# A change to a kernel

A Trainium2 kernel in raw Bass. Each change is traced through the code before it is run; then its result is given, and at the end why.

## The inputs

From the reference program:

~~~python
D_MODEL = 2048
BATCH = 1
SEQ = 128
DEPTH = 1
DEC_BATCH = 1
DEC_SEQ = 256
PAST_LEN = 128
GRID_W = 64
D_MIX = D_MODEL
D_A = D_MIX // 2
D_B = D_MIX - D_A
HEAD_A = 64
H_A = D_A // HEAD_A
CHUNK = 128
H_B = 8
HEAD_B = D_B // H_B
LORA_W = 64
LORA_A = 64
N_SHIFT = 4 * D_A + 2 * LORA_W + 2 * LORA_A
P_IN = N_SHIFT + 2 * D_B
PK_HEADS = 8
D_KEY = 256
HALF_KEY = D_KEY // 2
N_KEYS = 128
N_EXPERTS = N_KEYS * N_KEYS
TOPK = 16
TOKEN_BLOCK = 128
EPS = 1e-6
GN_EPS = 64e-5
kernel_name = "hybrid_rwkv7_chunkgmlp_peer_diffusion_step"
F32 = jnp.float32
_drawn_inputs = setup_inputs
def setup_inputs(seed: int = 0) -> dict:
    key = jax.random.key(seed)
    ks = jax.random.split(key, 40)
    nrm = lambda i, shape, s: jax.random.normal(ks[i], shape, F32) * s
    D = D_MODEL
    return {
        'x_prompt': nrm(0, (BATCH, SEQ, D), 1.0),
        'x_sample': nrm(1, (DEC_BATCH, DEC_SEQ, D), 1.0),
        'c': nrm(2, (DEC_BATCH, D), 1.0),
        'state_fwd': nrm(3, (DEC_BATCH, DEPTH, H_A, HEAD_A, HEAD_A), 0.5),
        'state_bwd': nrm(4, (DEC_BATCH, DEPTH, H_A, HEAD_A, HEAD_A), 0.5),
        'c_ctx': nrm(5, (D,), 1.0),
        'w_ada': nrm(6, (DEPTH, D, 6 * D), 0.5 * D ** -0.5),
        'b_ada': nrm(7, (DEPTH, 6 * D), 0.02),
        'g_pre1': 1.0 + nrm(8, (DEPTH, D), 0.02),
        'g_post1': 1.0 + nrm(9, (DEPTH, D), 0.02),
        'g_pre2': 1.0 + nrm(10, (DEPTH, D), 0.02),
        'g_post2': 1.0 + nrm(11, (DEPTH, D), 0.02),
        'w_in': nrm(12, (DEPTH, D, P_IN), D ** -0.5),
        'mu_shift': jax.random.uniform(ks[13], (DEPTH, N_SHIFT), F32),
        'w0': nrm(14, (DEPTH, 2, D_A), 0.5),
        'w2': nrm(15, (DEPTH, 2, LORA_W, D_A), 0.1),
        'a0': nrm(16, (DEPTH, 2, D_A), 0.3),
        'a2': nrm(17, (DEPTH, 2, LORA_A, D_A), 0.5 * LORA_A ** -0.5),
        'k_k': 0.85 + nrm(18, (DEPTH, D_A), 0.05),
        'k_a': 1.0 + nrm(19, (DEPTH, D_A), 0.05),
        'r_k': nrm(20, (DEPTH, H_A, HEAD_A), 0.1),
        'ln_x_w': 1.0 + nrm(21, (DEPTH, D_A), 0.02),
        'ln_x_b': nrm(22, (DEPTH, D_A), 0.02),
        'ln_v_w': 1.0 + nrm(23, (DEPTH, D_B), 0.02),
        'ln_v_b': nrm(24, (DEPTH, D_B), 0.02),
        'w_s': nrm(25, (DEPTH, H_B, CHUNK, CHUNK), CHUNK ** -0.5),
        'b_s': 1.0 + nrm(26, (DEPTH, H_B, CHUNK), 0.02),
        'w_out': nrm(27, (DEPTH, D_MIX, D), D_MIX ** -0.5),
        'w_query': nrm(28, (DEPTH, D, PK_HEADS * D_KEY), D ** -0.5),
        'sub_keys': nrm(29, (DEPTH, 2, PK_HEADS, N_KEYS, HALF_KEY), HALF_KEY ** -0.5),
        'expert_u': nrm(30, (DEPTH, N_EXPERTS, D), D ** -0.5),
        'expert_v': nrm(31, (DEPTH, N_EXPERTS, D), D ** -0.5),
    }
def setup_inputs(seed=0):
    import zlib
    import numpy as np
    out = dict(_drawn_inputs(seed))
    spreads = {}
    factors = {'state_fwd': 4.32,
     'state_bwd': 3.625,
     'g_post2': 8.0,
     'ln_x_w': 3.137,
     'ln_x_b': 3.403,
     'ln_v_w': 3.161,
     'ln_v_b': 3.412,
     'b_s': 3.206}
    for name, (base, spread) in spreads.items():
        noise = np.random.default_rng([zlib.crc32(name.encode()), seed]).standard_normal(out[name].shape)
        drawn = base * np.exp(spread * noise) if base else spread * noise
        out[name] = jnp.asarray(drawn.astype(out[name].dtype))
    for name, factor in factors.items():
        out[name] = (out[name] * factor).astype(out[name].dtype)
    return out
~~~

## The kernel

This version passes the check below. Parts that the changes do not touch are left out, as marked.

~~~python
from contextlib import ExitStack
import numpy as np
import concourse.bass as bass
from concourse import mybir
F32 = mybir.dt.float32
F32R = mybir.dt.float32r
U32 = mybir.dt.uint32
I32 = mybir.dt.int32
ALU = mybir.AluOpType
ACT = mybir.ActivationFunctionType
AX = mybir.AxisListType
P = 128
# ... lines 13 to 15 left out
T = CTX + LAT
TILES = T // P
# ... lines 18 to 20 left out
DB = D - DA
HEAD = 64
PAIRS = DA // P
NSHIFT = (4 * DA + 256) // P
NIN = NSHIFT + 2 * DB // P
HB = DB // P
# ... lines 27 to 29 left out
SLOTS = PKH * TOPK
EXP_HALF = float(np.exp(-0.5))
EPS = 1e-6
GN_EPS = 64e-5
RING = 2
CREDIT = 8
NEG = -3.0e38
Z_R, Z_K, Z_V, Z_G, Z_LW, Z_LA, Z_U, Z_VG = 0, 8, 16, 24, 32, 33, 34, 42
# ... lines 38 to 63 left out
COLS = {}
# ... lines 65 to 68 left out
    COLS[_name] = (_n, _w)
    _n += _w
NCOLS = _n
class Tally:
    def __init__(self, sem, start=0):
        self.sem, self.v = sem, start
class Chain:
    def __init__(self, eng, tally, it=None, per=0):
        self.eng, self.t, self.it, self.per, self.n = eng, tally, it, per, 0
    def at(self, n):
        v = self.t.v + n
        return v if self.it is None else self.it * self.per + v
    def done(self, ins):
        ins.then_inc(self.t.sem, 1)
        self.n += 1
        return self.n
    def wait(self, n=None):
        self.eng.wait_ge(self.t.sem, self.at(self.n if n is None else n))
    def link(self, ins):
        self.done(ins)
        self.wait()
    def close(self, passes=1):
        assert self.it is None or self.n == self.per, (self.n, self.per)
        self.t.v += self.n * passes
        self.n = 0
class Signal:
    def __init__(self, tally, per):
        self.t, self.per, self.n = tally, per, 0
    def inc(self, ins):
        ins.then_inc(self.t.sem, 1)
        self.n += 1
        return self.n
    def wait(self, eng, it, n):
        assert 1 <= n <= self.per, (n, self.per)
        eng.wait_ge(self.t.sem, it * self.per + self.t.v + n)
    def close(self, passes):
        assert self.n % self.per == 0, (self.n, self.per)
        self.t.v += self.per * passes
        self.n = 0
def build_program(nc, x_t, c_t, cols_in, tables_in, spread_in, w_ada, w_in, w2a2, w_s, b_s, state_t, w_out, w_query,
                  keys_t, expert_u, expert_v, u_rows, y_out, state_out):
    ctx = ExitStack()
    def sem(name, start=0):
        return Tally(ctx.enter_context(nc.semaphore(name)), start)
    def sb(stack, name, shape, dt=F32):
        return stack.enter_context(nc.sbuf_tensor(name, shape, dt))
    with ctx:
        ps = ctx.enter_context(nc.psum_tensor("ps", [P, 8, 512], F32))
        x = sb(ctx, "x", [P, KD, T])
        cols = sb(ctx, "cols", [P, NCOLS])
# ... lines 119 to 123 left out
        def table(name):
            n = TABLE_NAMES.index(name)
            return tab[:, n, :] if n < NTAB else scan_tab[:, n - NTAB, :]
# ... lines 127 to 132 left out
        loads = sem("loads")
# ... lines 134 to 146 left out
        act_to_dve = sem("act_to_dve")
# ... lines 148 to 151 left out
        class Stream:
# ... lines 153 to 156 left out
            def split(self, it, n, before=0):
                m = len(self.lows)
                t = self.lows[n % m]
                return t.sem, it * (self.per // m) + (t.v + n // m + 1 - before // m)
            def first(self, sp, weights):
# ... lines 162 to 177 left out
            def low(self, eng, it, n, ops=nc.vector):
                hi, lo = self.parts[n % len(self.parts)]
                eng.wait_ge(hi_ready.sem, it * self.per + hi_ready.v + n + 1)
                ops.tensor_tensor(lo, self.raw[n % len(self.raw)], hi.bitcast(F32), ALU.subtract
                                  ).then_inc(self.lows[n % len(self.lows)].sem, 1)
            def product(self, pe, it, n, bank, input_block=None):
                hi, lo = self.parts[n % len(self.parts)]
                pe.wait_ge(*self.split(it, n))
                pe.wait_ge(bank_free.sem, it * self.per + bank_free.v + n + 1 - RING)
# ... lines 187 to 203 left out
            def two_drains(self, eng, parts, split, drains):
                first, both = parts[0] // RING, (parts[0] + parts[1]) // RING
                for start, end, drain in ((0, first, drains[0]), (first, both - 1, drains[1])):
# ... lines 207 to 250 left out
        class Modulate:
# ... lines 252 to 255 left out
            def vector(self, dve, split, scaled=False):
                dst = self.dst
                def low(k):
                    dve.wait_ge(act_to_dve.sem, act_to_dve.v + k + 1)
                    nc.vector.tensor_tensor(hlo[:, k, :], dst[:, k, :], hhi[:, k, :].bitcast(F32),
                                            ALU.subtract).then_inc(dve_to_pe.sem, 1)
                def context(k):
                    dve.wait_ge(dve_to_act.sem, dve_to_act.v + k + 1)
                    nc.vector.tensor_scalar(dst[:, k, 0:CTX], dst[:, k, 0:CTX], mod[:, self.scale_at + k, 0:1],
                                            mod[:, self.shift_at + k, 0:1], ALU.mult, ALU.add).then_inc(ctx_modulated.sem, 1)
# ... lines 266 to 277 left out
            def scalar(self, act, split, scaled=False):
                dst = self.dst
                ch = Chain(act, act_chain)
                for k in range(KD):
                    act.wait_ge(dve_to_act.sem, dve_to_act.v + k + 1)
                    ch.done(nc.scalar.activation(dst[:, k, CTX:T], dst[:, k, CTX:T], ACT.Identity,
                                                 bias=mod[:, self.shift_at + k, 1:2], scale=mod[:, self.scale_at + k, 1:2]))
                    ch.wait()
                    act.wait_ge(ctx_modulated.sem, ctx_modulated.v + k + 1)
                    nc.scalar.activation(hhi[:, k, :], dst[:, k, :], ACT.Copy).then_inc(act_to_dve.sem, 1)
# ... lines 288 to 294 left out
        with ExitStack() as s_scope, nc.Block() as block:
# ... lines 296 to 318 left out
            def _(sp):
# ... lines 320 to 322 left out
                for n in range(ADA_FRONT):
                    if n == 2:
                        sp.dma_start(cols[:, :], cols_in).then_inc(cols_in_.sem, 16)
# ... lines 326 to 330 left out
                sp.dma_start(scan_tab[:, :, :], tables_in[:, NTAB:]).then_inc(loads.sem, 16)
                st.load(sp, NIN, w_in, start=1)
                sp.wait_ge(loads.sem, 16)
# ... lines 334 to 365 left out
            def _(act):
# ... lines 367 to 374 left out
                for n in range(ADA_FRONT):
# ... lines 376 to 379 left out
                    if n == 3:
                        act.wait_ge(pe_to_act.sem, 1)
                        nc.scalar.activation(rstd[:, :], ps[:, 7, 0:T], ACT.Sqrt, bias=eps[:, 0:1]).then_inc(act_to_dve.sem, 1)
# ... lines 383 to 404 left out
            def _(dve):
# ... lines 406 to 417 left out
                dve.wait_ge(act_to_dve.sem, 1)
# ... lines 419 to 429 left out
                def drain_shift(it, u):
# ... lines 431 to 446 left out
                    nc.vector.scalar_tensor_tensor(out=zl, in0=near[:, CTX:T], scalar=mu1[:, 2, bass.ds(j, 1)], in1=zl,
                                                   op0=ALU.mult, op1=ALU.add).then_inc(shifted.sem, 1)
# ... lines 449 to 461 left out
        c32_ready, ada_kept = sem("c32_ready"), sem("ada_kept")
        g_scope = ExitStack()
# ... lines 464 to 472 stand in the diff
            vt = sb(c_scope, "vt", [P, RING, T])
            norm = sb(c_scope, "norm", [P, PAIRS, T])
            squared, squares_sum, root_ready, inverse_ready = sem("squared"), sem("squares_sum"), sem("root_ready"), sem("inverse_ready")
# ... lines 476 to 487 stand in the diff
            def _(pe):
                for j in range(HB):
                    last = pe.matmul(ps[:, 0, 0:T], table("mean_db"), vz[:, j, :], start=(j == 0), stop=(j == HB - 1))
# ... lines 491 to 500 left out
                pe.wait_ge(loads.sem, loads.v + 48)
# ... lines 502 to 509 left out
                def over_heads(j):
                    if j == 0:
                        pe.wait_ge(inverse_ready.sem, 1)
                    if j >= RING:
                        pe.wait_ge(heads_scaled.sem, j - RING + 1)
                    pe.matmul(ps[:, 6 + j % RING, 0:T], spread[:, j * P:(j + 1) * P], inv[:, :], start=True, stop=True
                              ).then_inc(inverse_spread.sem, 1)
                def mix(j):
# ... lines 518 to 538 stand in the diff
                    act.wait_ge(dve_to_act.sem, dve_to_act.v + c + 1)
# ... lines 540 to 543 left out
                nc.scalar.activation(rstd[:, :], ps[:, 1, 0:T], ACT.Sqrt, bias=eps[:, 0:1]).then_inc(act_to_dve.sem, 1)
                def affine(j):
# ... lines 546 to 548 left out
                    nc.scalar.activation(vn[:, j % RING, :], vz[:, j, :], ACT.Identity, bias=col("ln_v_b", j), scale=col("ln_v_w", j)
                                         ).then_inc(vn_ready.sem, 1)
                def copy(j):
                    act.wait_ge(vn_turned.sem, j + 1)
# ... lines 553 to 563 stand in the diff
                ch.done(nc.vector.tensor_scalar(ka1[:, :], col("k_a", 0, PAIRS), -1.0, 1.0, ALU.mult, ALU.add))
                dve.wait_ge(pe_to_dve.sem, pe_to_dve.v + 1)
                for c in range(HB // 2):
                    v2 = vz[:, 2 * c:2 * c + 2, :]
                    nc.vector.tensor_tensor(v2, v2, ps[:, 0:1, 0:T].to_broadcast([P, 2, T]), ALU.subtract).then_inc(dve_to_act.sem, 1)
# ... lines 569 to 571 left out
                dve.wait_ge(act_to_dve.sem, act_to_dve.v + 1)
                ch.link(nc.vector.reciprocal(rstd[:, :], rstd[:, :]))
                ch.close()
                def scale(j):
                    nc.vector.tensor_tensor(vz[:, j, :], vz[:, j, :], rstd[:, :], ALU.mult).then_inc(v_scaled.sem, 1)
                def key(j):
# ... lines 578 to 594 stand in the diff
            root_ready.v += 1
# ... lines 596 to 602 left out
            dve_to_act.v += HB // 2
            act_to_dve.v += 1
        with ExitStack() as d_scope, nc.Block() as block:
# ... lines 606 to 629 stand in the diff
            tn = free[:, 0]
            xl = z[:, Z_VG:Z_VG + HB, :].rearrange("p b t -> p (b t)").rearrange("p (n g a t) -> p n g a t", n=2, g=GR, a=TILES)
            tt = buf("tt", [P, GR, TILES, P])
            vtok = buf("vtok", [P, T])
# ... lines 634 to 639 left out
            ada_row = buf("ada_row", [P, P])
            PER_PAIR = (3 * KD * 2 - ADA_FRONT) // PAIRS
            ADA_SLOTS = [(1, 0), (1, 2), (2, 0), (2, 2), (3, 0), (3, 2), (4, 0), (5, 0)]
            TURN = [(0, 1, 2), (0, 2, 1)]
# ... lines 644 to 656 stand in the diff
            init_ready, init_ready_dve = signal("init_ready", 2), signal("init_ready_dve", 2)
            xl_reset = sem("xl_reset")
            turned, tn_ready = signal("tn_turned", GR), signal("tn_ready", GR)
            xs_, xm = signal("x_products", NL * GR), signal("x_masked", NL * GR)
# ... lines 661 to 666 left out
            state_sum = signal("state_sum", 2)
            state_out_ready = signal("state_out_ready", 4)
            y_sum = signal("y_sum", 1)
            every = [v_copied, gates_in, gates, centred, factors, multiplied, halves, operands, bonus_in,
# ... lines 671 to 681 stand in the diff
            def early(t, g, b):
# ... lines 683 to 690 left out
            def _(sp):
                def load_lora(it):
                    sp.dma_start(lora[:, :, :], w2a2[bass.ds(it, 1)].rearrange("o p a c -> (o p) a c")
                                 ).then_inc(lora_landed.sem, 16)
# ... lines 695 to 698 left out
                def one(it, front):
                    sp.dma_start(s_in[:, :, :], state_t[bass.ds(it, 1)].rearrange("o p a c -> (o p) a c")
                                 ).then_inc(state_landed.sem, 16)
                    if front:
                        gates_in.wait(sp, it, 4)
# ... lines 704 to 707 left out
                    sp.dma_start(state_out[bass.ds(it, 1)].rearrange("o p a c -> (o p) a c"), s_new[:, :, :]
                                 ).then_inc(stores.sem, 16)
# ... lines 710 to 716 stand in the diff
            @block.gpsimd
            def _(pool):
# ... lines 719 to 724 left out
                for it in range(PAIRS):
# ... lines 726 to 734 left out
                    for lv, b in enumerate(LEVELS):
                        for g in range(GR):
                            tt_products.wait(pool, it, lv * GR + g + 1)
                            nc.gpsimd.tensor_copy(early(whole(xl[:, lv % 2], g), g, b),
                                                  early(table("ident"), g, b).to_broadcast([P, TILES, HEAD // b, b])
                                                  ).then_inc(xl_reset.sem, 1)
                    bonus_used.wait(pool, it, 1)
                    nc.gpsimd.tensor_scalar(zb(Z_K, it), zb(Z_K, it), colr("ln_x_b", it), None, ALU.add)
# ... lines 743 to 760 stand in the diff
                    nc.scalar.activation(ada_row[:, :], ps[:, 7, 0:P], ACT.Copy).then_inc(ada_out.sem, 1)
# ... lines 762 to 766 left out
                def one(it, more):
# ... lines 768 to 773 left out
                    for g in range(GR):
                        turned.wait(act, it, g + 1)
                        tn_ready.inc(nc.scalar.activation(tn[:, g], tiled(ps[:, INIT_BANK[g], 0:T]), ACT.Copy))
# ... lines 777 to 783 stand in the diff
                            ada_copy(it, ADA_SLOTS.index((n // GR, g)))
                        tt_products.wait(act, it, n + 1)
# ... lines 786 to 795 stand in the diff
                            rhs_in.wait(act, it, 2 * n + d + 1)
                            rhs_ready.inc(nc.scalar.activation(rs[d][:, 0:w], ps[:, 0 + d, 0:P * w].rearrange("p (a h v) -> p a h v", a=w, h=2), ACT.Copy))
# ... lines 798 to 803 left out
                    if not more:
                        nc.scalar.activation(zb(Z_G, it), zb(Z_G, it), ACT.Sigmoid)
# ... lines 806 to 863 stand in the diff
                    for d in range(2):
                        halves.inc(nc.vector.tensor_copy(half[d][:, :], half_next[d][:, :]))
# ... lines 866 to 886 left out
                    def state_starts():
                        dve.wait_ge(state_landed.sem, it * 16 + 16)
# ... lines 889 to 899 left out
                    for lv, b in enumerate(LEVELS):
# ... lines 901 to 909 left out
                        for g in range(GR):
# ... lines 911 to 913 left out
                            tadds.inc(nc.vector.tensor_tensor(t, dense(ps[:, 2 + g % 2, 0:TILES * HEAD], b), t, ALU.add))
# ... lines 915 to 921 stand in the diff
                    for d in range(2):
# ... lines 923 to 928 left out
                        ch.link(nc.vector.tensor_tensor(stm[d][:, :], ps[:, 6 + d, P:2 * P], s0[d][:, 0, :], ALU.add))
                        starts.inc(nc.vector.scalar_tensor_tensor(out=s0[d][:, 1, :], in0=stm[d][:, :], scalar=half2[d][:, 0:1],
# ... lines 931 to 951 stand in the diff
                        pe.wait_ge(c32_ready.sem, 2)
                        if it < PAIRS - 1:
                            gates.wait(pe, it + 1, 4)
# ... lines 955 to 962 left out
                def one(it, more):
                    for d in range(2):
                        multiplied.wait(pe, it, 2 * d + 2)
# ... lines 966 to 970 left out
                    v_copied.wait(pe, it, 1)
# ... lines 972 to 974 left out
                    gates.wait(pe, it, 4)
# ... lines 976 to 991 left out
                    def turn_first(g):
# ... lines 993 to 998 left out
                        turned.inc(last)
                    toks_ready.wait(pe, it, 3)
                    turn_first(0)
# ... lines 1002 to 1009 stand in the diff
                            for d in range(2):
# ... lines 1011 to 1021 left out
                    def x_product(lv, g):
# ... lines 1023 to 1031 left out
                        xs_.inc(last)
                    turn_first(2)
                    turn_first(3)
# ... lines 1035 to 1042 stand in the diff
                            if g == 2 and (lv, g) in ADA_SLOTS:
                                ada(it, ADA_SLOTS.index((lv, g)))
# ... lines 1045 to 1069 left out
                        if lv == 0:
                            if more:
                                gates.wait(pe, it + 1, 4)
# ... lines 1073 to 1113 left out
                    solved_ready.wait(pe, it, 4)
                    state_out_ready.wait(pe, it, 4)
# ... lines 1116 to 1123 stand in the diff
            for sg_ in every:
                sg_.close(PAIRS)
# ... lines 1126 to 1129 left out
        def add_to_residual(branch, gate_at, squares=None, out=None):
# ... lines 1131 to 1134 left out
            with nc.Block() as block:
                @block.vector
                def _(dve):
                    ch = Chain(dve, dve_chain)
                    scaled = {}
                    def scale(k):
# ... lines 1141 to 1151 left out
                    if squares is not None:
                        dve.wait_ge(act_to_dve.sem, act_to_dve.v + 1)
                        ch.done(nc.vector.reciprocal(rstd[:, :], rstd[:, :]))
                    ch.close()
                if squares is not None:
                    @block.scalar
                    def _(act):
# ... lines 1159 to 1162 left out
                        nc.scalar.activation(rstd[:, :], ps[:, 7, 0:T], ACT.Sqrt, bias=eps[:, 0:1]).then_inc(act_to_dve.sem, 1)
# ... lines 1164 to 1190 left out
        with ExitStack() as n_scope, nc.Block() as block:
# ... lines 1192 to 1200 left out
            def _(sp):
                sp.dma_start(spread[:, :], spread_in).then_inc(loads.sem, 16)
                st.first(sp, w_out)
                sp.wait_ge(loads.sem, loads.v + 16)
                sp.dma_start(x[:, :, :], x_t).then_inc(loads.sem, 16)
                st.load(sp, KD, w_out, start=1)
                sp.wait_ge(loads.sem, loads.v + 32)
            @block.tensor
            def _(pe):
                for j in range(PAIRS):
                    pe.matmul(ps[:, j, 0:T], table("head_mean"), z[:, j, :], start=True, stop=True).then_inc(gn_mean.sem, 1)
# ... lines 1212 to 1216 left out
                pe.wait_ge(loads.sem, loads.v + 16)
# ... lines 1218 to 1238 left out
                pe.matmul(ps[:, 7, 0:T], table("mean_d"), square_sum, start=True, stop=True).then_inc(pe_to_act.sem, 1)
# ... lines 1240 to 1245 left out
            def _(act):
# ... lines 1247 to 1252 left out
                nc.scalar.activation(hhi[:, PAIRS:KD, :], z[:, Z_U:Z_U + HB, :], ACT.Copy).then_inc(y_high.sem, 1)
# ... lines 1254 to 1267 left out
                nc.scalar.activation(rstd[:, :], ps[:, 7, 0:T], ACT.Sqrt, bias=eps[:, 0:1]).then_inc(act_to_dve.sem, 1)
            @block.vector
            def _(dve):
                for j in range(PAIRS):
                    dve.wait_ge(gn_mean.sem, j + 1)
                    nc.vector.tensor_tensor(z[:, j, :], z[:, j, :], ps[:, j, 0:T], ALU.subtract).then_inc(gn_dev.sem, 1)
# ... lines 1274 to 1276 left out
                nc.vector.tensor_tensor(hlo[:, PAIRS:KD, :], z[:, Z_U:Z_U + HB, :], hhi[:, PAIRS:KD, :].bitcast(F32),
                                        ALU.subtract).then_inc(y_split.sem, 1)
                def scale(j):
                    dve.wait_ge(inverse_spread.sem, inverse_spread.v + j + 1)
                    nc.vector.tensor_tensor(z[:, j, :], z[:, j, :], ps[:, 4 + j % 4, 0:T], ALU.mult).then_inc(heads_scaled.sem, 1)
                def add(j):
                    dve.wait_ge(heads_scaled.sem, heads_scaled.v + j + 1)
                    nc.vector.scalar_tensor_tensor(out=z[:, j, :], in0=z[:, j, :], scalar=col("ln_x_w", j), in1=z[:, Z_K + j, :],
                                                   op0=ALU.mult, op1=ALU.add).then_inc(y_summed.sem, 1)
                def low(j):
                    dve.wait_ge(y_high.sem, j + 2)
                    nc.vector.tensor_tensor(hlo[:, j, :], z[:, j, :], hhi[:, j, :].bitcast(F32), ALU.subtract).then_inc(y_split.sem, 1)
# ... lines 1289 to 1311 left out
                dve.wait_ge(act_to_dve.sem, act_to_dve.v + 1)
# ... lines 1313 to 1347 left out
        gates = sb(ctx, "gates", [P, TILES, SLOTS])
        halves_at = sb(ctx, "halves_at", [P, 2 * TILES * SLOTS])
        first, second = [halves_at[:, n * TILES * SLOTS:(n + 1) * TILES * SLOTS].rearrange("p (t s) -> p t s", t=TILES) for n in range(2)]
# ... lines 1351 to 1435 left out
        def low_of(eng, ops, m):
            r = m % 2
            eng.wait_ge(w_high.sem, m + 1)
            ops.tensor_tensor(wlo[:, r], u_raw[raw_at(m)], whi[:, r].bitcast(F32), ALU.subtract).then_inc(w_low[r].sem, 1)
# ... lines 1440 to 1453 left out
        with nc.Block() as block:
            @block.sync
            def _(sp):
                def load(r, src):
                    sp.dma_start(u_raw[r], src).then_inc(w_landed[r].sem, 16)
# ... lines 1459 to 1509 left out
                def groups(r, at):
                    sp.dma_start(gate_in[:, r].rearrange("p e t -> p (e t)"),
                                 gate_table[:, bass.ds(at, 2), :].rearrange("p e t -> p (e t)")).then_inc(gate_landed[r].sem, 16)
                    sp.dma_start(act_in[:, r].rearrange("p e t -> p (e t)"),
                                 act_table[:, bass.ds(at, 2), :].rearrange("p e t -> p (e t)")).then_inc(gate_landed[r].sem, 16)
# ... lines 1515 to 1534 left out
            def _(act):
# ... lines 1536 to 1569 left out
                nc.scalar.activation(gates[:, :, :], gates[:, :, :], ACT.Exp).then_inc(gates_exp.sem, 1)
                act.wait_ge(slots_turned.sem, 1)
                nc.scalar.activation(slot[:, :, :], ps[:, 4:7, 0:LAT], ACT.Copy).then_inc(slots_here.sem, 1)
                def gate_quad(q):
                    act.wait_ge(fa_mask.sem, q + 1)
                    for t in range(4):
                        f = fa[:, (4 * q) % 8 + t, :]
                        nc.scalar.activation(f, f, ACT.Copy, scale=slot[:, 0, 4 * q + t:4 * q + t + 1]).then_inc(fa_act.sem, 1)
# ... lines 1578 to 1658 left out
                nc.scalar.activation(accs[:, :], accs[:, :], ACT.Copy, scale=tok_sum[:, 0:1]).then_inc(evicted.sem, 1)
            @block.tensor
            def _(pe):
# ... lines 1662 to 1771 left out
                srcs = [lambda k: accs[:, k * P:(k + 1) * P], lambda k: done_tok[:, 0, k * P:(k + 1) * P],
# ... lines 1773 to 1810 left out
            def _(dve):
# ... lines 1812 to 1933 left out
                def rest(it, n):
# ... lines 1935 to 1937 left out
                    nc.vector.tensor_tensor(wlo[:, r], source, whi[:, r].bitcast(F32), ALU.subtract).then_inc(w_low[r].sem, 1)
# ... lines 1939 to 1960 left out
                nc.vector.tensor_tensor(dots[:, :], dots[:, :], gates[:, 0, :], ALU.mult).then_inc(weights_ready.sem, 1)
# ... lines 1962 to 2068 left out
~~~

## The check

Each version is built for the chip and then run in the instruction-level simulator with its race detector on. The run must end, and the outputs must be finite and agree with the reference within bounds. A version can fail by a data race, a semaphore race, a deadlock, NaN or inf, wrong values, a read of memory that it has not written, or a refusal by the build. The simulator fills memory that was never written with NaN and refuses most reads of bytes that still belong to an earlier tile. The race detector takes semaphore waits and drains, with what follows from them, as order. Queue order serves between TensorE's matmuls and transposes, except in the row-tile case below; on another engine it does not order a compute instruction's write after an earlier compute instruction's read, whatever the distance. It also counts as data races, when nothing orders them, two engines on one PSUM bank and 32-partition quadrant, reads included; two matmuls from different row tiles of one tiling mode into one bank and quadrant; and two Pool instructions in which different Q7 cores both read or both write the same 16 partitions, the cores being counted from each operand's start partition. A wait on an engine's compute instruction covers its earlier compute instructions. Most reads of SBUF or PSUM bytes last written under another tensor's name are refused, padding included.

## Change 1, to the kernel above

~~~diff
--- before.py
+++ after.py
@@ -464,9 +464,95 @@
         wide = sb(g_scope, "wide", [P, HB, T])
         kk = sb(g_scope, "kk", [P, PAIRS, T])
         ka1 = sb(g_scope, "ka1", [P, PAIRS])
+        lora = sb(g_scope, "lora", [P, 2, P])
+        sg = [sb(g_scope, f"sg{d}", [P, T]) for d in range(2)]
+        aa = [sb(g_scope, f"aa{d}", [P, T]) for d in range(2)]
+        cum = sb(g_scope, "cum", [P, T])
+        cen = [sb(g_scope, f"cen{d}", [P, T]) for d in range(2)]
+        cex = [sb(g_scope, f"cex{d}", [P, T]) for d in range(2)]
+        fac = [[sg[0], cex[0], sb(g_scope, "fac0", [P, T])], [sg[1], cen[1], sb(g_scope, "fac1", [P, T])]]
+        tot = [sb(g_scope, f"tot{d}", [P, TILES]) for d in range(2)]
+        half_next = [sb(g_scope, f"halfnext{d}", [P, TILES]) for d in range(2)]
+        kd = [sb(g_scope, f"kd{d}", [P, T]) for d in range(2)]
+        bq = aa
+        kq = [fac[0][2], fac[1][2]]
+        def signal(name, per):
+            return Signal(sem(name), per)
+        gates_in, gates = signal("gates_in", 4), signal("gates", 4)
+        centred, factors, multiplied = signal("centred", 2), signal("factors", 2), signal("multiplied", 4)
+        front_chain, lora_landed = sem("front_chain"), sem("lora_landed")
+        FRONT = 20
+        FRONT_IN_ROUND = ((2, 8), (3, 4, 9), (5, 10), (6, 7), (13, 14, 11), (12, 15), (16, 17), ())
+        def zb(first, it):
+            return z[:, bass.ds(it + first, 1), :].rearrange("p o t -> p (o t)")
+        def colr(name, it, more=0):
+            return cols[:, bass.ds(it + (COLS[name][0] + more), 1)]
+        def front_sums(pe, it, n, banks=(6, 7)):
+            if n == 0:
+                pe.wait_ge(lora_landed.sem, it * 16 + 16)
+            if n >= 2:
+                gates.wait(pe, it, n - 1)
+            r = slice(64 * (n // 2), 64 * (n // 2) + 64)
+            gates_in.inc(pe.matmul(ps[:, banks[n % 2], 0:T], lora[r, n % 2, :], z[r, (Z_LW, Z_LA)[n % 2], :], start=True, stop=True))
+        def front_gates(act, it, d, banks=(6, 7)):
+            gates_in.wait(act, it, 2 * d + 1)
+            gates.inc(nc.scalar.activation(sg[d][:, :], ps[:, banks[0], 0:T], ACT.Sigmoid, bias=colr("w0", it, PAIRS * d)))
+            gates_in.wait(act, it, 2 * d + 2)
+            gates.inc(nc.scalar.activation(aa[d][:, :], ps[:, banks[1], 0:T], ACT.Sigmoid, bias=colr("a0", it, PAIRS * d)))
+        def front_factors(act, it, d):
+            centred.wait(act, it, d + 1)
+            srcs = ((cen[d], -EXP_HALF), (cex[d], -EXP_HALF), (cen[d], EXP_HALF)) if d == 0 else (
+                (cex[d], EXP_HALF), (cen[d], EXP_HALF), (cex[d], -EXP_HALF))
+            for i, (src, sc) in enumerate(srcs):
+                nc.scalar.activation(fac[d][i][:, :], src[:, :], ACT.Exp, scale=sc)
+            factors.inc(nc.scalar.activation(half_next[d][:, :], tot[d][:, :], ACT.Exp, scale=-EXP_HALF))
+        def front_step(dve, it, n):
+            d = n // 4 if n < 8 else (n - 8) // 5
+            fc = Chain(dve, front_chain, it, FRONT)
+            if n < 8:
+                k = n % 4
+                fc.n = 7 * d + (0, 3, 4, 7)[k]
+                if k == 0:
+                    gates.wait(dve, it, 2 * d + 1)
+                    if d:
+                        fc.wait(7)
+                    for i in range(TILES):
+                        c = slice(i * P, (i + 1) * P)
+                        fc.done(nc.vector.tensor_tensor_scan(cum[:, c], table("ones"), sg[d][:, c], 0.0, ALU.mult, ALU.add))
+                elif k == 1:
+                    fc.wait()
+                    fc.done(nc.vector.tensor_scalar(tot[d][:, :], cum[:, P - 1:T:P], 0.5, None, ALU.mult))
+                elif k == 2:
+                    fc.wait()
+                    for i in range(TILES):
+                        c = slice(i * P, (i + 1) * P)
+                        fc.done(nc.vector.tensor_scalar(cen[d][:, c], cum[:, c], tot[d][:, i:i + 1], None, ALU.subtract))
+                else:
+                    fc.wait()
+                    centred.inc(nc.vector.tensor_tensor(cex[d][:, :], cen[d][:, :], sg[d][:, :], ALU.subtract))
+            else:
+                k = (n - 8) % 5
+                fc.n = 14 + 3 * d + k
+                if k == 0:
+                    gates.wait(dve, it, 2 * d + 2)
+                    fc.done(nc.vector.tensor_scalar(kd[d][:, :], aa[d][:, :], colr("k_a", it), ka1[:, bass.ds(it, 1)], ALU.mult, ALU.add))
+                elif k == 1:
+                    fc.wait()
+                    fc.done(nc.vector.tensor_tensor(kd[d][:, :], kd[d][:, :], zb(Z_K, it), ALU.mult))
+                elif k == 2:
+                    fc.done(nc.vector.tensor_tensor(aa[d][:, :], kk[:, bass.ds(it, 1), :].rearrange("p o t -> p (o t)"),
+                                                    aa[d][:, :], ALU.mult))
+                elif k == 3:
+                    factors.wait(dve, it, d + 1)
+                    fc.wait()
+                    multiplied.inc(nc.vector.tensor_tensor(bq[d][:, :], aa[d][:, :], fac[d][2][:, :], ALU.mult))
+                else:
+                    multiplied.wait(dve, it, 2 * d + 1)
+                    multiplied.inc(nc.vector.tensor_tensor(kq[d][:, :], kd[d][:, :], fac[d][2][:, :], ALU.mult))
         with ExitStack() as c_scope, nc.Block() as block:
             wsp = sb(c_scope, "wsp", [P, HB, P])
-            bsp = sb(c_scope, "bsp", [1, HB, P])
+            bsp = sb(c_scope, "bsp", [P, HB, P])
+            biased = sb(c_scope, "biased", [P, RING, T])
             spread = sb(c_scope, "spread", [16, PAIRS * P])
             inv = sb(c_scope, "inv", [16, T])
             vn = sb(c_scope, "vn", [P, RING, T])
@@ -476,12 +562,14 @@
             inverse_spread, heads_scaled = sem("inverse_spread"), sem("heads_scaled")
             vz = z[:, Z_VG:Z_VG + HB, :]
             v_scaled, vn_ready, vn_turned, vt_ready = sem("v_scaled"), sem("vn_ready"), sem("vn_turned"), sem("vt_ready")
-            mixed, gated = sem("mixed"), sem("gated")
+            tanh_done = sem("tanh_done")
+            mixed, bias_added = sem("mixed"), sem("bias_added")
             @block.sync
             def _(sp):
                 sp.dma_start(wsp[:, :, :], w_s).then_inc(loads.sem, 16)
-                sp.dma_start(bsp[:, :, :], b_s).then_inc(loads.sem, 16)
+                sp.dma_start(bsp[:, :, :], b_s.to_broadcast([P, HB, P])).then_inc(loads.sem, 16)
                 sp.dma_start(spread[:, :], spread_in).then_inc(loads.sem, 16)
+                sp.dma_start(lora[:, :, :], w2a2[0]).then_inc(lora_landed.sem, 16)
                 for r in range(3):
                     sp.dma_start(ada_buf[r], w_ada[ADA_FRONT + r]).then_inc(mod_landed[r].sem, 16)
             @block.tensor
@@ -518,21 +606,28 @@
                     u = j % RING
                     pe.wait_ge(vt_ready.sem, j + 1)
                     if j >= RING:
-                        pe.wait_ge(gated.sem, j - RING + 1)
+                        pe.wait_ge(bias_added.sem, j - RING + 1)
                     for c in range(TILES):
-                        out = ps[:, 4 + u, c * P:(c + 1) * P]
-                        pe.matmul(out, table("ones")[0:1, :], bsp[:, j, :], start=True, stop=False)
-                        last = pe.matmul(out, vt[:, u, c * P:(c + 1) * P], wsp[:, j, :], start=False, stop=True)
+                        last = pe.matmul(ps[:, 4 + u, c * P:(c + 1) * P], vt[:, u, c * P:(c + 1) * P], wsp[:, j, :],
+                                         start=True, stop=True)
                     last.then_inc(mixed.sem, 1)
+                pe.wait_ge(tanh_done.sem, 1)
+                front_sums(pe, 0, 0, (0, 1))
+                over_heads(0)
+                pe.wait_ge(act_to_dve.sem, act_to_dve.v + 1)
+                front_sums(pe, 0, 1, (0, 1))
                 for j in range(HB):
-                    over_heads(j)
+                    if j:
+                        over_heads(j)
                     turn(j)
+                    if j in (1, 2):
+                        front_sums(pe, 0, j + 1, (0, 1))
                     if j:
                         mix(j - 1)
                 mix(HB - 1)
             @block.scalar
             def _(act):
-                nc.scalar.activation(z[:, Z_LW, :], z[:, Z_LW, :], ACT.Tanh)
+                nc.scalar.activation(z[:, Z_LW, :], z[:, Z_LW, :], ACT.Tanh).then_inc(tanh_done.sem, 1)
                 for j in range(PAIRS):
                     nc.scalar.activation(norm[:, j, :], z[:, Z_K + j, :], ACT.Square, scale=col("k_k", j)).then_inc(squared.sem, 1)
                 for c in range(HB // 2):
@@ -553,11 +648,16 @@
                     if j >= RING:
                         act.wait_ge(mixed.sem, j - RING + 1)
                     nc.scalar.activation(vt[:, j % RING, :], ps[:, 2 + j % RING, 0:T], ACT.Copy).then_inc(vt_ready.sem, 1)
+                front_gates(act, 0, 0, (0, 1))
                 affine(0)
                 for j in range(HB):
                     if j + 1 < HB:
                         affine(j + 1)
                     copy(j)
+                    if j == 2:
+                        front_gates(act, 0, 1, (0, 1))
+                    if j in (3, 4):
+                        front_factors(act, 0, j - 3)
             @block.vector
             def _(dve):
                 ch = Chain(dve, dve_chain)
@@ -578,17 +678,28 @@
                     dve.wait_ge(inverse_spread.sem, j + 1)
                     nc.vector.scalar_tensor_tensor(out=kk[:, j, :], in0=z[:, Z_K + j, :], scalar=col("k_k", j), in1=ps[:, 6 + j % RING, 0:T],
                                                    op0=ALU.mult, op1=ALU.mult).then_inc(heads_scaled.sem, 1)
+                def add_bias(j):
+                    dve.wait_ge(mixed.sem, j + 1)
+                    nc.vector.tensor_tensor(biased[:, j % RING, :].rearrange("p (c t) -> p c t", c=TILES),
+                                            ps[:, 4 + j % RING, 0:T].rearrange("p (c t) -> p c t", c=TILES),
+                                            bsp[:, j:j + 1, :].to_broadcast([P, TILES, P]), ALU.add).then_inc(bias_added.sem, 1)
                 def gate(j):
-                    dve.wait_ge(mixed.sem, j + 1)
-                    nc.vector.tensor_tensor(z[:, Z_U + j, :], z[:, Z_U + j, :], ps[:, 4 + j % RING, 0:T], ALU.mult).then_inc(gated.sem, 1)
+                    dve.wait_ge(bias_added.sem, j + 1)
+                    nc.vector.tensor_tensor(z[:, Z_U + j, :], z[:, Z_U + j, :], biased[:, j % RING, :], ALU.mult)
                 scale(0)
                 scale(1)
                 key(0)
+                dve.wait_ge(loads.sem, loads.v + 64)
+                for n in range(2):
+                    front_step(dve, 0, n)
                 for j in range(HB):
                     if j + 2 < HB:
                         scale(j + 2)
                     if j + 1 < HB:
                         key(j + 1)
+                    add_bias(j)
+                    for n in FRONT_IN_ROUND[j]:
+                        front_step(dve, 0, n)
                     gate(j)
             squared.v += PAIRS
             squares_sum.v += 1
@@ -606,24 +717,12 @@
             def buf(name, shape):
                 return sb(d_scope, name, shape)
             GR = 4
-            lora = buf("lora", [P, 2, P])
             s_in = buf("s_in", [P, 2, HEAD])
             s_new = buf("s_new", [P, 2, HEAD])
             vs = buf("vs", [P, T])
-            sg = [buf(f"sg{d}", [P, T]) for d in range(2)]
-            aa = [buf(f"aa{d}", [P, T]) for d in range(2)]
-            cum = buf("cum", [P, T])
             bon = buf("bon", [P, T])
-            cen = [buf(f"cen{d}", [P, T]) for d in range(2)]
-            cex = [buf(f"cex{d}", [P, T]) for d in range(2)]
-            fac = [[sg[0], cex[0], buf("fac0", [P, T])], [sg[1], cen[1], buf("fac1", [P, T])]]
-            tot = [buf(f"tot{d}", [P, TILES]) for d in range(2)]
-            half_next = [buf(f"halfnext{d}", [P, TILES]) for d in range(2)]
             half = [buf(f"half{d}", [P, TILES]) for d in range(2)]
             half2 = [buf(f"halftwo{d}", [P, 1]) for d in range(2)]
-            kd = [buf(f"kd{d}", [P, T]) for d in range(2)]
-            bq = aa
-            kq = [fac[0][2], fac[1][2]]
             kr = [buf(f"kr{d}", [P, TILES, 2, P]) for d in range(2)]
             G = buf("G", [P, GR, TILES, 4, P])
             free = wide[:, :, :].rearrange("p b t -> p (b t)").rearrange("p (n g a t) -> p n g a t", n=2, g=GR, a=TILES)
@@ -644,13 +743,9 @@
             heads = [slice(0, HEAD), slice(HEAD, P)]
             LEVELS = (2, 4, 8, 16, 32, 64)
             NL = len(LEVELS)
-            def signal(name, per):
-                return Signal(sem(name), per)
             y_copied, state_stored = sem("y_copied"), sem("state_stored")
-            lora_landed, state_landed = sem("lora_landed"), sem("state_landed")
-            v_copied, gates_in, gates = signal("v_copied", 1), signal("gates_in", 4), signal("gates", 4)
-            centred, factors = signal("centred", 2), signal("factors", 2)
-            multiplied = signal("multiplied", 4)
+            state_landed = sem("state_landed")
+            v_copied = signal("v_copied", 1)
             halves, operands = signal("halves", 2), signal("operands", 2)
             bonus_in, bonus_sum, bonus_used = signal("bonus_in", 1), signal("bonus_sum", 1), signal("bonus_used", 1)
             scores, scores_masked = signal("scores", 12), signal("scores_masked", 12)
@@ -671,11 +766,6 @@
                      bonus_sum, bonus_used, scores, scores_masked, init_ready, init_ready_dve, turned, tn_ready, xs_, xm, tps, tadds, tt_products,
                      tt_ready, toks, toks_ready, starts, rhs_in, rhs_ready, solved, solved_ready, state_sum,
                      state_out_ready, y_sum]
-            front_chain = sem("front_chain")
-            def zb(first, it):
-                return z[:, bass.ds(it + first, 1), :].rearrange("p o t -> p (o t)")
-            def colr(name, it, more=0):
-                return cols[:, bass.ds(it + (COLS[name][0] + more), 1)]
             def tiled(t):
                 return t.rearrange("p (a t) -> p a t", a=TILES)
             INIT_BANK = (3, 0, 1, 2)
@@ -710,7 +800,6 @@
                     load_ada(PER_PAIR * it + PER_PAIR + 2)
                     sp.wait_ge(stores.sem, it * 16 + stores.v + 16)
                     sp.sem_inc(state_stored.sem, 1)
-                load_lora(0)
                 for it in range(PAIRS - 1):
                     one(it, True)
                 one(PAIRS - 1, False)
@@ -743,18 +832,6 @@
                 ch.close(PAIRS)
             @block.scalar
             def _(act):
-                K = EXP_HALF
-                def front_gates(it, d):
-                    gates_in.wait(act, it, 2 * d + 1)
-                    gates.inc(nc.scalar.activation(sg[d][:, :], ps[:, 6, 0:T], ACT.Sigmoid, bias=colr("w0", it, PAIRS * d)))
-                    gates_in.wait(act, it, 2 * d + 2)
-                    gates.inc(nc.scalar.activation(aa[d][:, :], ps[:, 7, 0:T], ACT.Sigmoid, bias=colr("a0", it, PAIRS * d)))
-                def front_factors(it, d):
-                    centred.wait(act, it, d + 1)
-                    srcs = ((cen[d], -K), (cex[d], -K), (cen[d], K)) if d == 0 else ((cex[d], K), (cen[d], K), (cex[d], -K))
-                    for i, (src, sc) in enumerate(srcs):
-                        nc.scalar.activation(fac[d][i][:, :], src[:, :], ACT.Exp, scale=sc)
-                    factors.inc(nc.scalar.activation(half_next[d][:, :], tot[d][:, :], ACT.Exp, scale=-K))
                 def ada_copy(it, slot):
                     act.wait_ge(ada_used.sem, ADA_FRONT + PER_PAIR * it + slot + 1)
                     act.wait_ge(ada_turned.sem, ADA_FRONT + PER_PAIR * it + slot)
@@ -777,7 +854,7 @@
                     if more:
                         operands.wait(act, it, 2)
                         halves.wait(act, it, 2)
-                        front_gates(it + 1, 0)
+                        front_gates(act, it + 1, 0)
                     for n in range(NL * GR):
                         g, b = n % GR, LEVELS[n // GR]
                         if (n // GR, g) in ADA_SLOTS:
@@ -786,10 +863,10 @@
                         tt_ready.inc(nc.scalar.activation(late(whole(tt, g), g, b), dense(ps[:, 4 + g % 2, 0:TILES * HEAD], b), ACT.Copy))
                         if more:
                             if n == 0:
-                                front_gates(it + 1, 1)
+                                front_gates(act, it + 1, 1)
                                 nc.scalar.activation(zb(Z_G, it), zb(Z_G, it), ACT.Sigmoid)
                             elif n in (7, 11):
-                                front_factors(it + 1, n // 4 - 1)
+                                front_factors(act, it + 1, n // 4 - 1)
                     for turn, w in ((0, 2), (2, 1)):
                         n = 0 if turn == 0 else 1
                         for d in range(2):
@@ -806,58 +883,11 @@
                     y_sum.wait(act, it, 1)
                     nc.scalar.activation(zb(Z_R, it), ps[:, 5, 0:T], ACT.Copy).then_inc(y_copied.sem, 1)
                 act.sem_inc(y_copied.sem, 1)
-                for step in (front_gates, front_factors):
-                    for d in range(2):
-                        step(0, d)
                 for it in range(PAIRS - 1):
                     one(it, True)
                 one(PAIRS - 1, False)
             @block.vector
             def _(dve):
-                FRONT = 20
-                def front_step(it, n):
-                    d = n // 4 if n < 8 else (n - 8) // 5
-                    fc = Chain(dve, front_chain, it, FRONT)
-                    if n < 8:
-                        k = n % 4
-                        fc.n = 7 * d + (0, 3, 4, 7)[k]
-                        if k == 0:
-                            gates.wait(dve, it, 2 * d + 1)
-                            if d:
-                                fc.wait(7)
-                            for i in range(TILES):
-                                c = slice(i * P, (i + 1) * P)
-                                fc.done(nc.vector.tensor_tensor_scan(cum[:, c], table("ones"), sg[d][:, c], 0.0, ALU.mult, ALU.add))
-                        elif k == 1:
-                            fc.wait()
-                            fc.done(nc.vector.tensor_scalar(tot[d][:, :], cum[:, P - 1:T:P], 0.5, None, ALU.mult))
-                        elif k == 2:
-                            fc.wait()
-                            for i in range(TILES):
-                                c = slice(i * P, (i + 1) * P)
-                                fc.done(nc.vector.tensor_scalar(cen[d][:, c], cum[:, c], tot[d][:, i:i + 1], None, ALU.subtract))
-                        else:
-                            fc.wait()
-                            centred.inc(nc.vector.tensor_tensor(cex[d][:, :], cen[d][:, :], sg[d][:, :], ALU.subtract))
-                    else:
-                        k = (n - 8) % 5
-                        fc.n = 14 + 3 * d + k
-                        if k == 0:
-                            gates.wait(dve, it, 2 * d + 2)
-                            fc.done(nc.vector.tensor_scalar(kd[d][:, :], aa[d][:, :], colr("k_a", it), ka1[:, bass.ds(it, 1)], ALU.mult, ALU.add))
-                        elif k == 1:
-                            fc.wait()
-                            fc.done(nc.vector.tensor_tensor(kd[d][:, :], kd[d][:, :], zb(Z_K, it), ALU.mult))
-                        elif k == 2:
-                            fc.done(nc.vector.tensor_tensor(aa[d][:, :], kk[:, bass.ds(it, 1), :].rearrange("p o t -> p (o t)"),
-                                                            aa[d][:, :], ALU.mult))
-                        elif k == 3:
-                            factors.wait(dve, it, d + 1)
-                            fc.wait()
-                            multiplied.inc(nc.vector.tensor_tensor(bq[d][:, :], aa[d][:, :], fac[d][2][:, :], ALU.mult))
-                        else:
-                            multiplied.wait(dve, it, 2 * d + 1)
-                            multiplied.inc(nc.vector.tensor_tensor(kq[d][:, :], kd[d][:, :], fac[d][2][:, :], ALU.mult))
                 def one(it, more):
                     ch = Chain(dve, dve_chain, it, 9)
                     factors.wait(dve, it, 2)
@@ -915,7 +945,7 @@
                             if n == 0:
                                 state_starts()
                             elif more and n >= 2:
-                                front_step(it + 1, n - 2)
+                                front_step(dve, it + 1, n - 2)
                     bonus_sum.wait(dve, it, 1)
                     v_copied.wait(dve, it, 1)
                     bonus_used.inc(nc.vector.tensor_tensor(zb(Z_K, it), ps[:, 6, 0:T], vs[:, :], ALU.mult))
@@ -931,21 +961,12 @@
                                                                   in1=table("head_sum"), op0=ALU.mult, op1=ALU.mult))
                     dve.wait_ge(state_stored.sem, it + 1)
                     y_sum.wait(dve, it, 1)
-                for n in range(18):
-                    front_step(0, n)
                 for it in range(PAIRS - 1):
                     one(it, True)
                 one(PAIRS - 1, False)
                 dve_chain.v += 9 * PAIRS
             @block.tensor
             def _(pe):
-                def front(it, n):
-                    if n == 0:
-                        pe.wait_ge(lora_landed.sem, it * 16 + 16)
-                    if n >= 2:
-                        gates.wait(pe, it, n - 1)
-                    r = slice(64 * (n // 2), 64 * (n // 2) + 64)
-                    gates_in.inc(pe.matmul(ps[:, 6 + n % 2, 0:T], lora[r, n % 2, :], z[r, (Z_LW, Z_LA)[n % 2], :], start=True, stop=True))
                 def ada(it, slot):
                     j = PER_PAIR * it + slot
                     if slot == 0:
@@ -1002,8 +1023,8 @@
                     turn_first(1)
                     scores_masked.wait(pe, it, 12)
                     if more:
-                        front(it + 1, 0)
-                        front(it + 1, 1)
+                        front_sums(pe, it + 1, 0)
+                        front_sums(pe, it + 1, 1)
                     last_y = [None]
                     def y_of(tile):
                         if tile:
@@ -1035,8 +1056,8 @@
                     for g in range(GR):
                         x_product(0, g)
                     if more:
-                        front(it + 1, 2)
-                        front(it + 1, 3)
+                        front_sums(pe, it + 1, 2)
+                        front_sums(pe, it + 1, 3)
                     for lv, b in enumerate(LEVELS):
                         for g in range(GR):
                             m = lv * GR + g
@@ -1116,8 +1137,6 @@
                     for tile in range(1, TILES):
                         y_of(tile)
                     y_sum.inc(last_y[0])
-                for n in range(4):
-                    front(0, n)
                 for it in range(PAIRS - 1):
                     one(it, True)
                 one(PAIRS - 1, False)
~~~

### Trace

1. The diff, in order.
- Scope g: `lora`, `sg`, `aa`, `cum`, `cen`, `cex`, `fac`, `tot`, `half_next`, `kd` move up from scope d. The signals `gates_in`, `gates`, `centred`, `factors`, `multiplied`, `front_chain`, `lora_landed` move too, and the front helpers take an engine, `front_sums` and `front_gates` also banks.
- Block c buffers: `bsp` grows from one partition to 128, and `biased` [P, RING, T] is new.
- Block c semaphores and SP: `tanh_done` and `bias_added` are new, `gated` goes. SP issues `w2a2[0]` on `lora_landed`.
- Block c PE: the K=1 bias matmul goes. `front_sums` 0..3 run into banks 0 and 1.
- Block c ACT: the Tanh increments, with `front_gates` and `front_factors` for pair 0.
- Block c DVE: a wait on `loads`, 18 front steps, and `add_bias` before `gate`.
- Block d: the pair-0 prologues on SP, ACT, DVE and PE are removed, and calls pass their engine.

2. Moved buffers. Does anything in block c use them before definition? They are opened in `g_scope` before the block. The same names serve block d, so `half_next`, `bq` and `kq` keep their bytes and names. T is 384 (CTX 128 plus LAT 256), so a [P, T] float buffer takes 1536 bytes per partition. The moved set was already live in block d. Block c gains `bsp` at 4096 bytes and `biased` at 3072. No total can be formed from the printed lines, and the growth in block c is small beside the 24576 bytes of `G` that only block d has.

3. Lora load. `w2a2[bass.ds(it, 1)].rearrange("o p a c -> (o p) a c")` shows the source as [pairs, P, 2, P], so `w2a2[0]` is [P, 2, P] and matches. `front_sums(pe, 0, 0)` waits `lora_landed` at 16, and one DMA gives 16. The next load in block d comes after `gates_in.wait(sp, it, 4)`. Counts agree for it=0 and it=1 (32).

4. PSUM bank 0. Does the n=0 sum overwrite the mean while DVE still reads it? DVE reads `ps[:, 0:1, 0:T]` and increments `dve_to_act`. ACT waits `dve_to_act.v + c + 1` to square, and the variance matmul in bank 1 needs those squares. Its wait on PE is in left-out lines. In addition, the n=0 write follows the variance matmuls in PE's queue, so the order holds if they wait for the squares, as their operand requires.

5. PSUM bank 1. The rstd Sqrt reads it and increments `act_to_dve`. PE waits `act_to_dve.v + 1` before n=1. That closes it.

6. Row tiles. n=0 uses rows 0:64 and n=2 rows 64:128, both into bank 0. n=2 waits `gates` at 1, the ACT read after `gates_in` 1, so the two matmuls are ordered. n=3 waits `gates` at 2 likewise. Tanh output is read after `tanh_done` at 1.

7. ACT and PE order. ACT's first `front_gates` needs sums 0 and 1. Sum 1 needs `over_heads(0)`, hence `inverse_ready`, and the rstd Sqrt, which ACT issued earlier. No cycle shows. At j=2 ACT needs sums 2 and 3, issued by PE at j=1 and j=2; PE at j=2 waits in `turn` on affine outputs already made and in `mix(1)` only after issuing sum 3. That has no cycle by itself.

8. `biased` has two slots. Does `add_bias(2)` overwrite slot 0 while `gate(0)` may still read it? `gate(1)` waits `bias_added` at 2, the increment of `add_bias(1)`, which stands after `gate(0)` on the same queue. A wait on an engine's compute instruction covers its earlier compute instructions, so `gate(0)` is complete before `add_bias(2)`. The same holds for j=7 through `gate(6)`. PE waits `bias_added` at j-1 before rewriting bank 4 + j%2, so j=2 needs 1 and j=7 needs 6. Both are given by the right drains.

9. Front steps. The rounds hold 2,8 / 3,4,9 / 5,10 / 6,7 / 13,14,11 / 12,15 / 16,17; with 0,1 before the loop all 18 steps appear once. Chain increments number 3+1+3 for each d in the first phase, reaching 14. Step 4 waits 7 before rewriting `cum`, and steps 13 and 14 must precede 11. In fact step 10 makes the chain 17, while step 13 has `fc.n = 17`, so its increment is the 18th, as before. Step 11 waits `factors` 1 and chain 17. ACT issues that at j=3 after `centred` 1 from round 1. Is the count for step 11 the same as its place? `fc.n = 14 + 3` = 17 at k=3, d=0, which steps 8, 9 and 10 supply. It closes.

10. Correction to step 9: step 13 gives d=1, k=0, so `fc.n` is 17 and its own increment makes 18; the run then reaches 20, equal to `FRONT`.

11. The DVE wait on loads. DVE runs `scale(0)`, `scale(1)`, `key(0)`, then `dve.wait_ge(loads.sem, loads.v + 64)`. Who raises `loads` in block c? The whole SP body stands in the diff: `wsp` +16, `bsp` +16, `spread` +16. `lora` raises `lora_landed` and the three ada loads raise `mod_landed[r]`. The sum is 48.

12. Could `loads.v` lag the real value by 16? PE in this block waits `loads.v + 48`, just before it needs `wsp` and `spread` (and formerly `bsp`), three DMAs. If the base lagged by 16, that wait could pass with one of the three missing, and the race detector would have refused the passing version. The scan_tab load before is counted with `loads.sem, 16`, and block n counts from `loads.v + 16` for its one spread. The bookkeeping update itself is in left-out lines, but these waits fix it. So the semaphore stops at `loads.v + 48`, 16 short.

13. Consequence. DVE stops after `key(0)`. `bias_added` stays at 0, so PE halts by `mix(2)` if not earlier, for want of `scale(2)` and `key(1)`. ACT halts with them. Block c never ends, so block n's SP load that would raise `loads` is never reached. The Trainium skill on hangs names an unsatisfiable semaphore wait as a usual cause.

14. Block d. The removed prologues took their waits with them, and the pair-0 signals are satisfied from block c: `gates_in` 4, `gates` 4, `centred` 2, `factors` 2, `multiplied` 4. The `every` list still closes them.

15. Weighing. The bank reuse and `biased` ring close by steps 4 to 8. The wait for 64 against 48 available fails on every schedule, before any front step on DVE. The forecast is a hang.

Verdict before the run: it deadlocks (chance of passing: 4 in 100).

### Result

The version deadlocked.

~~~text
DeadlockException: Deadlock detected!
simulate(): machine quiescent with 5 timeline(s) still parked — deadlock:
  Core 0: SP waits for PL, PL waits for SP.
  The program has branches, so an instruction said to be still to come may never run.
  Core 0: SP is stuck at I-1974 (EventSemaphore, just before kernel.py:790): barrier_Pool_Activation_PE_DVE_SP_release (Sem97) is 0 and must be >= 1. PL I-1977 (EventSemaphore, just before kernel.py:808) would add 4, but comes 1 instruction after I-1976, where PL is stuck; 4 more instructions would add to it.
  Core 0: PL is stuck at I-1976 (EventSemaphore, just before kernel.py:808): barrier_Pool_Activation_PE_DVE_SP_gather (Sem96) is 1 and must be >= 4. SP I-12378 (Drain, just before kernel.py:1221) would add 1, but comes 95 instructions after I-1974, where SP is stuck; 18 more instructions would add to it.
  Core 0: PE is stuck at I-1686 (EventSemaphore, just before kernel.py:596): vn_ready (Sem151) is 2 and must be >= 3. ACT I-1796 (Activation, kernel.py:644) would add 1, but comes 1 instruction after I-1795, where ACT is stuck; 5 more instructions would add to it.
  Core 0: ACT is stuck at I-1795 (EventSemaphore, just before kernel.py:644): v_scaled (Sem150) is 2 and must be >= 3. DVE I-1872 (TensorTensor, kernel.py:676) would add 1, but comes 5 instructions after I-1866, where DVE is stuck; 5 more instructions would add to it.
  ... the rest is left out
~~~

## Trying a fix

Steps 11 to 13 found it: DVE, stuck at I-1866, waits for `loads.v + 64` where SP gives 48, so `v_scaled` stays at 2. Ask 48. Step 9 missed another unmet count: `front_step` 9 needs 15, its place gives 11; front steps must run in numeric order.

~~~diff
--- before.py
+++ after.py
@@ -483,5 +483,5 @@
         front_chain, lora_landed = sem("front_chain"), sem("lora_landed")
         FRONT = 20
-        FRONT_IN_ROUND = ((2, 8), (3, 4, 9), (5, 10), (6, 7), (13, 14, 11), (12, 15), (16, 17), ())
+        FRONT_IN_ROUND = ((2, 3), (4, 5), (6, 7), (8, 9, 10), (11, 12, 13), (14, 15), (16, 17), ())
         def zb(first, it):
             return z[:, bass.ds(it + first, 1), :].rearrange("p o t -> p (o t)")
@@ -690,5 +690,5 @@
                 scale(1)
                 key(0)
-                dve.wait_ge(loads.sem, loads.v + 64)
+                dve.wait_ge(loads.sem, loads.v + 48)
                 for n in range(2):
                     front_step(dve, 0, n)
~~~

The three DMAs supply 48, and `lora` keeps `lora_landed`. In numeric order every `fc.wait` asks what earlier steps gave, 20 in all, as in block d. Step 4 needs gate 3, which ACT gives at j=2 without awaiting that round's end; factor 1 comes at j=3, before round 4 needs it, and factor 2 at j=4. The risk left is a race or a bank order in left-out lines. Chance of passing: 85 in 100.

The patched version passed the check.

The pass confirms the two edits together; neither ran alone, and no run showed the hang at front step 9. The patched version was not run on a chip. The patch cures the fault and gives up only the early places of steps 8 to 10, 13 and 14. "must run in numeric order" is too strong: steps 3, 7, 11 and 12 raise no chain count, so by the counts step 13 could precede 11, an order that was not run. The forecast's ACT order rests partly on left-out lines.

## Why change 1 failed

A wait may ask only for a count that its own semaphore can reach without any instruction that is itself held up by the wait; the code's arithmetic decides this. Before the change only PE read `bsp`, behind `loads.v + 48`, and `for n in range(18)` kept the chain counts of pair 0 in step. A chip would hang too: the Trainium skill's "Debugging Trainium Hangs" page names unsatisfiable semaphore waits as a cause.

The trace in hindsight. The verdict before the run was right. Step 11 decided it, 48 against 64, and step 12 supported the base from the kept `loads.v + 48`, though the bookkeeping line is left out. The printed messages do not name the semaphore that DVE waits on. PE, past `over_heads(2)`, shows `key(0)` done; `v_scaled` at 2 puts DVE before `scale(2)`; and ACT, held in `affine(2)`, has already raised the gate that front step 0 waits for. Only the wait on `loads` can hold DVE there. The result and the pass with 48 bear that base out.

Step 9 is false in part. "step 10 makes the chain 17": in the printed order its increment would be the 14th (7, then steps 8, 4, 9, 5 and 10 give 8, 11, 12, 13, 14). "13 and 14 must precede 11": step 11 waits for 17, which in numeric order steps 0 to 10 supply; the patched version runs 13 and 14 after 11. The trace thus missed that step 9 of the front waits for 15 with 11 issued, a second hang behind the first.

Step 2 miscounts the growth in block c. `bsp` already reserved its 4096 bytes on all partitions when it was [1, HB, P], so it adds nothing. The moved buffers are new to block c: thirteen [P, T] buffers (19968 bytes), `lora` (1024) and the small ones (48). With `biased` that is 24112 bytes, not small beside the 24576 of `G`. The verdict did not rest on it.

Step 4 rested on left-out PE waits.

To carry over. When a DMA is added on its own semaphore, recount the increments of each semaphore before trusting a new wait. When steps of one engine with fixed counts on that engine's own chain are reordered, add up the increments issued before each wait in the new order.
